# A change to a kernel

A Trainium2 kernel in Tile for eight cores. Each change is traced through the code before it is run; then its result is given, and at the end why.

## The inputs

From the reference program:

~~~python
D_MODEL = 2048
BATCH = 1
SEQ = 256
DEPTH = 1
RWKV_WIDTH = 1024
RWKV_HEAD_DIM = 64
RWKV_HEADS = RWKV_WIDTH // RWKV_HEAD_DIM
DECAY_LORA = 64
ICLR_LORA = 64
GN_EPS = 64e-5
MOBA_WIDTH = 1024
MOBA_HEAD_DIM = 64
MOBA_HEADS = MOBA_WIDTH // MOBA_HEAD_DIM
MOBA_BLOCK = 256
MOBA_TOPK = 3
QUERY_CHUNK = 16
RMS_EPS = 1e-6
NEG_INF = -1e30
IN_SPLITS = (RWKV_WIDTH, RWKV_WIDTH, RWKV_WIDTH, RWKV_WIDTH, DECAY_LORA, ICLR_LORA,
             MOBA_WIDTH, MOBA_WIDTH, MOBA_WIDTH, MOBA_WIDTH, D_MODEL, D_MODEL)
IN_COLS = 4 * RWKV_WIDTH + DECAY_LORA + ICLR_LORA + 4 * MOBA_WIDTH + 2 * D_MODEL
kernel_name = "hybrid_rwkv7_moba_gated_block"
_first_inputs = setup_float32
_narrow_inputs = setup_float32
~~~

The reference program's inputs, by name, type and shape, before any split over the cores:

~~~text
x: bfloat16 [1, 256, 2048]
norm_w: bfloat16 [1, 2048]
w_in: bfloat16 [1, 2048, 12416]
mu_r: bfloat16 [1, 1024]
mu_k: bfloat16 [1, 1024]
mu_v: bfloat16 [1, 1024]
mu_w: bfloat16 [1, 64]
mu_a: bfloat16 [1, 64]
w0: bfloat16 [1, 1024]
w_decay_up: bfloat16 [1, 64, 1024]
a0: bfloat16 [1, 1024]
w_iclr_up: bfloat16 [1, 64, 1024]
k_k: bfloat16 [1, 1024]
k_a: bfloat16 [1, 1024]
r_k: bfloat16 [1, 1024]
gn_w: bfloat16 [1, 1024]
gn_b: bfloat16 [1, 1024]
q_norm_w: bfloat16 [1, 64]
k_norm_w: bfloat16 [1, 64]
w_proj_rwkv: bfloat16 [1, 1024, 2048]
w_proj_moba: bfloat16 [1, 1024, 2048]
w_out: bfloat16 [1, 2048, 2048]
~~~

## The kernel

This version passes the check below.

~~~python
import contextlib
import numpy as np
import ml_dtypes
import concourse.bass as bass
import concourse.tile as tile
from concourse import mybir
ALL8 = ("core_a", "core_b", "hbm")
BF = mybir.dt.bfloat16
F32 = mybir.dt.float32
I32 = mybir.dt.int32
U16 = mybir.dt.uint16
AL = mybir.AluOpType
AF = mybir.ActivationFunctionType
AX = mybir.AxisListType
T = 256
KT = 16
CDEC = float(np.exp(-0.5))
def input_shard_spec():
    spec = {}
    for n in ("mu_r", "mu_k", "mu_v", "w0", "a0", "k_k", "k_a", "r_k", "gn_w", "gn_b"):
        spec[n] = (None, ALL8)
    for n in ("w_decay_up", "w_iclr_up", "w_proj_rwkv", "w_proj_moba", "w_out"):
        spec[n] = (None, None, ALL8)
    return spec
def _consts():
    i = np.arange(128)
    blk = (i[:, None] // 64) == (i[None, :] // 64)
    eye = np.eye(128)
    ii = i % 64
    j = np.arange(64)
    low = (j[None, :] < ii[:, None]) * 1.0
    upp = (j[None, :] > ii[:, None]) * 1.0
    c = [
        eye,
        eye - blk / 64.0,
        blk * 1.0,
        (i[:, None] < i[None, :]) * 1.0,
        (i[:, None] <= i[None, :]) * 1.0,
        (i[:, None] <= i[None, :]) * 1.0,
        low, upp, low, upp,
        np.where(i[None, :] > i[:, None], -1e30, 0.0),
        (j[None, :] == ii[:, None]) * 1.0,
        np.zeros((128, 64)),
    ]
    return np.concatenate(c, axis=1).astype(ml_dtypes.bfloat16)
def kernel(tc, ins, outs):
    nc = tc.nc
    out = outs[0]
    V, S, G, P = nc.vector, nc.scalar, nc.gpsimd, nc.tensor
    pid = nc.sync.partition_id()
    x = ins["x"][0]
    win = ins["w_in"][0].rearrange("(kt p) n -> p kt n", p=128)
    cdram = nc.inline_tensor(_consts(), name="kconsts")
    with (
        tc.sbuf_pool(name="sb", bufs=1) as sb,
        tc.sbuf_pool(name="lv", bufs=3) as lv,
        tc.psum_pool(name="ps", bufs=1) as ps,
    ):
        def st(shape, dt, name):
            return sb.tile(shape, dt, name=name)
        def pmm(shape, name, dt=F32):
            return ps.tile(shape, dt, name=name, tag="mm", bufs=2)
        def pc(shape, name, dt=F32):
            return ps.tile(shape, dt, name=name, tag="c", bufs=2)
        def pt(shape, name, dt=F32):
            return ps.tile(shape, dt, name=name, tag="t", bufs=2)
        yb_loc = st([128, T], BF, "yb_loc")
        yb_all = st([128, 8, T], BF, "yb_all")
        ya_loc = [st([128, 128], BF, f"ya_loc{h}") for h in range(2)]
        ya_all = [st([128, 8, 128], BF, f"ya_all{h}") for h in range(2)]
        m_loc = [st([128, 2, 128], BF, f"m_loc{h}") for h in range(2)]
        m_all = [st([128, 8, 2, 128], BF, f"m_all{h}") for h in range(2)]
        o_pieces = {(c, a): (st([128, n], BF, f"o_loc{c}{a}"), st([128, 8, n], BF, f"o_all{c}{a}"))
                    for c, a, n in ((0, 0, 256), (1, 0, 256))}
        shared = [yb_all, *ya_all, *m_all, *(p[1] for p in o_pieces.values())]
        with tc.collective(
            replica_groups=[list(range(8))], shared_outs=[t[:] for t in shared], sems=7
        ) as cc:
            sem_of = dict(zip([id(t) for t in shared], cc.sems))
            def gather(dst, src, pat):
                sem = sem_of[id(dst)]
                inc = cc.remote_dma_broadcast_einops(dst[:], src[:], remote_sem=sem, repeat=pat)
                cc.wait_inc(sem, inc, acquire=[dst[:]])
            warm = st([128, 8], F32, "warm")
            V.memset(warm[:], 0.0)
            zer = st([128, 384], BF, "zer")
            V.memset(zer[:], 0.0)
            rowsA = st([16, 128], BF, "rowsA")
            rowsB = st([8, 128], BF, "rowsB")
            V.memset(rowsB[:], 0.0)
            rowsC = st([8, 128], BF, "rowsC")
            V.memset(rowsC[:], 0.0)
            xs = st([128, 2, 2048], BF, "xs")
            ident = st([128, 128], BF, "ident")
            cst = st([128, 9, 128], BF, "cst")
            cent, ones_b, causal, eye64 = cst[:, 0], cst[:, 1], cst[:, 7], cst[:, 8, 0:64]
            upper, blk64 = cst[:, 2:5].bitcast(U16), cst[:, 5:7].bitcast(U16)
            wup = st([128, 128], BF, "wup")
            early = ("w0", "a0", "mu_l", "mu_k", "k_k", "k_a")
            late = ("mu_r", "r_k", "mu_v", "gn_w", "gn_b", "q_norm_w", "k_norm_w")
            def vrow(eng, n):
                t, i = (rowsB, early.index(n)) if n in early else (rowsC, late.index(n))
                if n in ("q_norm_w", "k_norm_w"):
                    eng.dma_start(out=t[i:i + 1, :].rearrange("p (a b) -> p a b", a=2),
                                  in_=ins[n][0:1, :].unsqueeze(1).broadcast_to([1, 2, 64]))
                elif n == "mu_l":
                    eng.dma_start(out=t[i:i + 1, 0:64], in_=ins["mu_w"][0:1, :])
                    eng.dma_start(out=t[i:i + 1, 64:128], in_=ins["mu_a"][0:1, :])
                else:
                    eng.dma_start(out=t[i:i + 1, :], in_=ins[n][0:1, :])
            def wload(name, base, width, dyn=True, cut=1):
                t = st([128, KT, width], BF, name)
                for i in range(cut):
                    ks = slice(i * KT // cut, (i + 1) * KT // cut)
                    src = win[:, ks, bass.ds(pid * width + base, width)] if dyn else win[:, ks, base:base + width]
                    nc.sync.dma_start(out=t[:, ks], in_=src)
                return t
            S.dma_start(out=rowsA[:], in_=ins["norm_w"][0].rearrange("(a b) -> a b", b=128))
            S.dma_start(out=ident[:], in_=cdram[:, 0:128])
            S.activation(out=warm[:], in_=warm[:], func=AF.Exp)
            for h in range(2):
                for tt in range(2):
                    nc.sync.dma_start(out=xs[:, tt, h * 1024:(h + 1) * 1024],
                                      in_=x[tt * 128:(tt + 1) * 128, h * 1024:(h + 1) * 1024])
            vrow(S, "mu_l")
            for n in ("w0", "a0"):
                vrow(G, n)
            w_l = st([128, KT, 128], BF, "w_l")
            for h in range(2):
                ks = slice(8 * h, 8 * h + 8)
                nc.sync.dma_start(out=w_l[:, ks], in_=win[:, ks, 4096:4224])
                for n in (("mu_k", "k_k", "k_a"), ())[h]:
                    vrow(nc.sync, n)
            G.dma_start(out=wup[0:64, :], in_=ins["w_decay_up"][0])
            G.dma_start(out=wup[64:128, :], in_=ins["w_iclr_up"][0])
            w_k = wload("w_k", 1024, 128, cut=4)
            for n in ("mu_r", "r_k"):
                vrow(nc.sync, n)
            cview = cdram[:, 128:1280].rearrange("p (a b) -> p a b", b=128)
            nc.sync.dma_start(out=cst[:, 0:2], in_=cview[:, 0:2])
            w_gb = st([128, KT, 256], BF, "w_gb")
            for h in range(2):
                ks = slice(8 * h, 8 * h + 8)
                nc.sync.dma_start(out=w_gb[:, ks], in_=win[:, ks, bass.ds(pid * 256 + 10368, 256)])
                if h == 0:
                    nc.sync.dma_start(out=cst[:, 2:9], in_=cview[:, 2:9])
                for n in (("mu_v",), ("gn_w", "gn_b", "q_norm_w", "k_norm_w"))[h]:
                    vrow(nc.sync, n)
            w_r = wload("w_r", 0, 128)
            w_v = wload("w_v", 2048, 128)
            w_q = wload("w_q", 4224, 128)
            w_kq = wload("w_kq", 5248, 128)
            w_za = wload("w_za", 3072, 128)
            w_vq = wload("w_vq", 6272, 128)
            w_zb = wload("w_zb", 7296, 128)
            w_ga = wload("w_ga", 8320, 256)
            w_m = st([128, 8, 256], BF, "w_m")
            nc.sync.dma_start(out=w_m[:], in_=ins["w_proj_moba"][0].rearrange("(kt p) n -> p kt n", p=128))
            w_r2 = st([128, 8, 256], BF, "w_r2")
            nc.sync.dma_start(out=w_r2[:], in_=ins["w_proj_rwkv"][0].rearrange("(kt p) n -> p kt n", p=128))
            w_o = st([128, KT, 256], BF, "w_o")
            nc.sync.dma_start(out=w_o[:], in_=ins["w_out"][0].rearrange("(kt p) n -> p kt n", p=128))
            xo = st([128, 2, 256], BF, "xo")
            nc.sync.dma_start(out=xo[:], in_=x[:, bass.ds(pid * 256, 256)].rearrange("(tt p) f -> p tt f", p=128))
            nhalf = st([128, 8], F32, "nhalf")
            V.memset(nhalf[:], -0.5)
            PE, DVE, ACT, POOL = (mybir.EngineType.PE, mybir.EngineType.DVE, mybir.EngineType.Activation,
                                  mybir.EngineType.Pool)
            order = contextlib.ExitStack()
            order.enter_context(tc.manual_schedule(engines={PE}))
            head = contextlib.ExitStack()
            head.enter_context(tc.manual_schedule(engines={DVE, ACT, POOL}))
            X = ps.tile([128, 3, 2, 64], F32, name="X", tag="X", bufs=1)
            for _ in range(11):
                P.matmul(X[:].rearrange("p a b c -> p (a b c)"), lhsT=zer[:, 0:128], rhs=zer[:], start=True,
                         stop=False, skip_group_check=True)
            ones = st([128, 128], F32, "ones")
            G.memset(ones[:], 1.0)
            one = st([128, T], F32, "one")
            G.memset(one[:], 1.0)
            cs = st([128, T + 1], F32, "cs")
            G.memset(cs[:, 0:1], 0.0)
            ss = st([128, 2, 2], F32, "ss")
            sqj = st([128, 2, 1024], BF, "sqj")
            def sumsq(eng, tt, h):
                sl = xs[:, tt, 1024 * h:1024 * h + 1024]
                if eng is S:
                    S.activation(out=sqj[:, 0], in_=sl, func=AF.Square, accum_out=ss[:, tt, h:h + 1])
                else:
                    V.tensor_tensor_reduce(out=sqj[:, 1], in0=sl, in1=sl, scale=1.0, scalar=0.0,
                                           op0=AL.mult, op1=AL.add, accum_out=ss[:, tt, h:h + 1])
            def rsqrt_pool(src, n, scale, eps, name):
                v = st([128, n], F32, f"{name}_v")
                V.tensor_scalar(out=v[:], in0=src, scalar1=scale, scalar2=eps, op0=AL.mult, op1=AL.add)
                r = st([128, n], F32, f"{name}_r")
                G.tensor_tensor(out=r[:], in0=v[:], in1=nhalf[:, 0:n], op=AL.pow)
                return r
            def rsqrt_dve(v, n, name):
                r = st([128, n], F32, f"{name}_r")
                t = st([128, n], F32, f"{name}_t")
                V.tensor_scalar(out=r[:].bitcast(I32), in0=v[:].bitcast(I32), scalar1=-0.5, scalar2=1597463007.0,
                                op0=AL.mult, op1=AL.add)
                for _ in range(2):
                    V.tensor_tensor(out=t[:], in0=r[:], in1=r[:], op=AL.mult)
                    V.scalar_tensor_tensor(out=t[:], in0=t[:], scalar=-0.5, in1=v[:], op0=AL.mult, op1=AL.mult)
                    V.scalar_tensor_tensor(out=r[:], in0=t[:], scalar=1.5, in1=r[:], op0=AL.add, op1=AL.mult)
                return r
            sumsq(V, 0, 0)
            sumsq(S, 1, 0)
            vpsA = pc([128, 16], "vpsA", BF)
            P.transpose(out=vpsA[:], in_=rowsA[:], identity=ident[0:16, 0:16])
            gv = st([128, 16], F32, "gv")
            V.tensor_copy(out=gv[:], in_=vpsA[:])
            hT = [None] * KT
            def transposed(q, eng):
                tp = (pc, pmm, pt)[q % 3]([128, 2, T], f"tp{q}")
                for tt in range(2):
                    for j in range(2):
                        kt = q * 2 + j
                        P.matmul(tp[:, j, tt * 128:(tt + 1) * 128], lhsT=xs[:, tt, kt * 128:(kt + 1) * 128],
                                 rhs=ident[:], start=True, stop=True)
                ht = st([128, 2, T], BF, f"hT{q}")
                if eng is S:
                    for j in range(2):
                        S.activation(out=ht[:, j], in_=tp[:, j], func=AF.Copy,
                                     scale=gv[:, 2 * q + j:2 * q + j + 1])
                else:
                    V.tensor_tensor(out=ht[:], in0=tp[:],
                                    in1=gv[:, 2 * q:2 * q + 2].unsqueeze(2).broadcast_to([128, 2, T]), op=AL.mult)
                hT[2 * q:2 * q + 2] = [ht[:, 0], ht[:, 1]]
            for q in range(4):
                transposed(q, V)
            sumsq(S, 0, 1)
            sumsq(S, 1, 1)
            for q, eng in ((4, V), (5, S), (6, S), (7, V)):
                transposed(q, eng)
            vx = st([128, 2], F32, "vx")
            G.tensor_tensor(out=vx[:], in0=ss[:, :, 0], in1=ss[:, :, 1], op=AL.add)
            G.tensor_scalar(out=vx[:], in0=vx[:], scalar1=1.0 / 2048, scalar2=1e-6, op0=AL.mult, op1=AL.add)
            rstd = st([128, 2], F32, "rstd")
            G.tensor_tensor(out=rstd[:], in0=vx[:], in1=nhalf[:, 0:2], op=AL.pow)
            def proj(w, name, c0=0):
                acc = pmm([128, T], name)
                for kt in range(KT):
                    P.matmul(acc[:], lhsT=w[:, kt, c0:c0 + 128], rhs=hT[kt], start=kt == 0, stop=kt == KT - 1)
                    yield
                return acc
            def proj_tok(w, name):
                acc = pmm([128, 2, 128], name)
                for kt in range(KT):
                    for tt in range(2):
                        P.matmul(acc[:, tt], lhsT=hT[kt][:, tt * 128:(tt + 1) * 128], rhs=w[:, kt],
                                 start=kt + tt == 0, stop=kt == KT - 1, skip_group_check=True)
                    yield
                return acc
            def scaled(acc, name):
                p = st([128, T], F32, f"p_{name}")
                V.tensor_tensor(out=p[:], in0=acc[:], in1=rB[:], op=AL.mult)
                return p
            def shifted(acc, dst, name, omu, mu):
                p = scaled(acc, name)
                V.tensor_scalar(out=dst[:], in0=p[:], scalar1=omu, scalar2=None, op0=AL.mult)
                V.scalar_tensor_tensor(out=dst[:, 1:T], in0=p[:, 0:T - 1], scalar=mu, in1=dst[:, 1:T],
                                       op0=AL.mult, op1=AL.add)
            def advance(gen, n):
                for _ in range(n):
                    next(gen)
            def finished(gen):
                while True:
                    try:
                        next(gen)
                    except StopIteration as e:
                        return e.value
            thb = st([128, 2, T], F32, "th_gb")
            tha = st([128, 2, T], F32, "th_ga")
            def do_gb():
                accs = [pmm([128, T], f"acc_gb{cg}") for cg in range(2)]
                for half in range(2):
                    for cg in range(2):
                        for kt in range(8 * half, 8 * half + 8):
                            P.matmul(accs[cg][:], lhsT=w_gb[:, kt, cg * 128:cg * 128 + 128], rhs=hT[kt],
                                     start=kt == 0, stop=kt == KT - 1)
                            yield
                        if half:
                            p = scaled(accs[cg], f"gb{cg}")
                            S.activation(out=thb[:, cg], in_=p[:], func=AF.Tanh, scale=0.5)
            def do_ga():
                for cg in range(2):
                    p = scaled((yield from proj(w_ga, f"acc_ga{cg}", cg * 128)), f"ga{cg}")
                    S.activation(out=tha[:, cg], in_=p[:], func=AF.Tanh, scale=0.5)
            rS, rk = st([128, T], F32, "rS"), st([128, T], BF, "rk")
            qkw = st([128, 1], F32, "qkw")
            def do_r():
                vecC = columns(rowsC, 1)
                col.update({n: vecC[:, i:i + 1] for i, n in enumerate(late)})
                one_minus("mu_r", "mu_v")
                G.tensor_tensor(out=qkw[:], in0=col["q_norm_w"], in1=col["k_norm_w"], op=AL.mult)
                acc = yield from proj(w_r, "acc_r")
                shifted(acc, rS, "rS", om["mu_r"][:], col["mu_r"])
                V.tensor_tensor(out=RA[:, :, 1], in0=rS[:].rearrange("p (c t) -> p c t", c=2), in1=Ei[:, :, 1:129],
                                op=AL.mult)
                V.scalar_tensor_tensor(out=rk[:], in0=rS[:], scalar=col["r_k"], in1=k2[:], op0=AL.mult, op1=AL.mult)
            vS = st([128, T], BF, "vS")
            def do_v():
                acc = yield from proj(w_v, "acc_v")
                shifted(acc, vS, "vS", om["mu_v"][:], col["mu_v"])
            ms = st([128, 8], F32, "ms")
            raws = []
            def do_tok(i, nm, w):
                acc = yield from proj_tok(w, f"acc_{nm}")
                rw = st([128, 4, 64], F32, f"raw_{nm}")
                S.copy(out=rw[:], in_=acc[:].rearrange("p a (h d) -> p (a h) d", h=2))
                sq_ = st([128, 4, 64], F32, f"sq_{nm}")
                G.tensor_tensor(out=sq_[:], in0=rw[:], in1=rw[:], op=AL.mult)
                V.tensor_reduce(out=ms[:, 4 * i:4 * i + 4], in_=sq_[:], axis=AX.X, op=AL.add)
                raws.append(rw)
            zs, gz = st([128, T], F32, "zs"), st([128, T], F32, "gz")
            def do_za():
                p = scaled((yield from proj(w_za, "acc_za")), "za")
                thz = st([128, T], F32, "thz")
                S.activation(out=thz[:], in_=p[:], func=AF.Tanh, scale=0.5)
                V.scalar_tensor_tensor(out=zs[:], in0=thz[:], scalar=1.0, in1=p[:], op0=AL.add, op1=AL.mult)
                S.activation(out=gz[:], in_=zs[:], func=AF.Copy, scale=col["gn_w"])
            vB = st([128, 2, 128], BF, "vB")
            def do_vq():
                acc = yield from proj_tok(w_vq, "vacc")
                for tt in range(2):
                    S.activation(out=vB[:, tt], in_=acc[:, tt], func=AF.Copy, scale=rstd[:, tt:tt + 1])
            zsb = st([128, T], F32, "zsb")
            def do_zb():
                p = scaled((yield from proj(w_zb, "acc_zb")), "zb")
                thzb = st([128, T], F32, "thzb")
                S.activation(out=thzb[:], in_=p[:], func=AF.Tanh, scale=0.5)
                V.scalar_tensor_tensor(out=zsb[:], in0=thzb[:], scalar=1.0, in1=p[:], op0=AL.add, op1=AL.mult)
            jobs = [("gb", do_gb()), ("r", do_r()), ("v", do_v()), ("q", do_tok(0, "q", w_q)),
                    ("k", do_tok(1, "k", w_kq)), ("za", do_za()), ("vq", do_vq()), ("zb", do_zb()), ("ga", do_ga())]
            def fill(n):
                while n and jobs:
                    try:
                        next(jobs[0][1])
                        n -= 1
                    except StopIteration:
                        jobs.pop(0)
            def need(name):
                while any(nm == name for nm, _ in jobs):
                    finished(jobs.pop(0)[1])
            def columns(rows, n):
                vps = (pc, pt)[n]([128, 8], f"vps{n}", BF)
                P.transpose(out=vps[:], in_=rows[:], identity=ident[0:8, 0:8])
                vec = st([128, 8], F32, f"vec{n}")
                V.tensor_copy(out=vec[:], in_=vps[:])
                return vec
            gl = proj(w_l, "acc_l")
            advance(gl, 12)
            rps = pt([128, T], "rps")
            for tt in range(2):
                dg = st([128, 128], F32, f"dg{tt}")
                V.tensor_scalar(out=dg[:], in0=ident[:], scalar1=rstd[:, tt:tt + 1], scalar2=None, op0=AL.mult)
                P.matmul(rps[:, tt * 128:(tt + 1) * 128], lhsT=ones[:], rhs=dg[:], start=True, stop=True)
            rB = st([128, T], F32, "rB")
            S.copy(out=rB[:], in_=rps[:])
            vec = columns(rowsB, 0)
            col = {n: vec[:, i:i + 1] for i, n in enumerate(early)}
            om = {}
            def one_minus(*ns):
                for n in ns:
                    om[n] = st([128, 1], F32, f"om_{n}")
                    G.tensor_scalar(out=om[n][:], in0=col[n], scalar1=-1.0, scalar2=1.0, op0=AL.mult, op1=AL.add)
            one_minus("mu_l")
            hw = st([128, 2], F32, "hw")
            G.tensor_scalar(out=hw[:], in0=vec[:, 0:2], scalar1=0.5, scalar2=None, op0=AL.mult)
            one_minus("mu_k")
            kkh = st([128, 1], F32, "kkh")
            G.tensor_scalar(out=kkh[:], in0=col["k_k"], scalar1=-0.5, scalar2=None, op0=AL.mult)
            ka = st([128, 2], F32, "ka")
            G.tensor_scalar(out=ka[:, 0:1], in0=col["k_a"], scalar1=0.5, scalar2=None, op0=AL.mult)
            G.tensor_scalar(out=ka[:, 1:2], in0=col["k_a"], scalar1=-0.5, scalar2=1.0, op0=AL.mult, op1=AL.add)
            NA0 = [st([128, 2, 2, 64], BF, f"NA0{h}") for h in range(2)]
            for h in range(2):
                G.memset(NA0[h][:], 0.0)
            acc = finished(gl)
            xl = st([128, T], F32, "xl")
            shifted(acc, xl, "xl", om["mu_l"][:], col["mu_l"])
            xwa = st([128, T], BF, "xwa")
            S.activation(out=xwa[0:64], in_=xl[0:64], func=AF.Tanh)
            V.tensor_copy(out=xwa[64:128], in_=xl[64:128])
            gk = proj(w_k, "acc_k")
            advance(gk, 12)
            ups = pc([128, T], "ups")
            P.matmul(ups[:], lhsT=wup[0:64, :], rhs=xwa[0:64, :], start=True, stop=True)
            aps_ = pc([128, T], "aps_")
            P.matmul(aps_[:], lhsT=wup[64:128, :], rhs=xwa[64:128, :], start=True, stop=True)
            acc = finished(gk)
            tu = st([128, T], F32, "tu")
            S.activation(out=tu[:], in_=ups[:], func=AF.Tanh, scale=0.5, bias=hw[:, 0:1])
            ta = st([128, T], F32, "ta")
            S.activation(out=ta[:], in_=aps_[:], func=AF.Tanh, scale=0.5, bias=hw[:, 1:2])
            kf = st([128, T], F32, "kf")
            G.tensor_scalar(out=kf[:], in0=ta[:], scalar1=ka[:, 0:1], scalar2=ka[:, 1:2], op0=AL.mult, op1=AL.add)
            M0 = [[st([128, 3, 128], BF, f"M0{c}{h}") for h in range(2)] for c in range(2)]
            for h in range(2):
                for c in range(2):
                    G.memset(M0[c][h][:], 0.0)
            V.tensor_tensor_scan(out=cs[:, 1:T + 1], data0=one[:], data1=tu[:], initial=0.0, op0=AL.add, op1=AL.add)
            refs = st([128, 5], F32, "refs")
            kS = st([128, T], F32, "kS")
            pk = scaled(acc, "kS")
            V.tensor_scalar(out=refs[:, 0:2], in0=cs[:, 64:193:128], scalar1=CDEC / 2, scalar2=None, op0=AL.mult)
            V.tensor_scalar(out=refs[:, 2:4], in0=cs[:, 64:193:128], scalar1=-CDEC / 2, scalar2=None, op0=AL.mult)
            V.tensor_scalar(out=kS[:], in0=pk[:], scalar1=om["mu_k"][:], scalar2=None, op0=AL.mult)
            V.scalar_tensor_tensor(out=kS[:, 1:T], in0=pk[:, 0:T - 1], scalar=col["mu_k"], in1=kS[:, 1:T],
                                   op0=AL.mult, op1=AL.add)
            Ei = st([128, 2, 129], F32, "Ei")
            En = st([128, 2, 128], F32, "En")
            def e_pos(c):
                S.activation(out=Ei[:, c], in_=cs[:, c * 128:c * 128 + 129], func=AF.Exp, scale=-CDEC / 2,
                             bias=refs[:, c:c + 1])
            def e_neg(c):
                S.activation(out=En[:, c], in_=cs[:, c * 128 + 1:c * 128 + 129], func=AF.Exp, scale=CDEC / 2,
                             bias=refs[:, 2 + c:3 + c])
            e_pos(0)
            e_pos(1)
            ksq = st([128, T], BF, "ksq")
            S.activation(out=ksq[:], in_=kS[:], func=AF.Square, scale=col["k_k"])
            e_neg(0)
            e_neg(1)
            b2 = st([128, T], F32, "b2")
            V.scalar_tensor_tensor(out=b2[:], in0=ta[:], scalar=1.0, in1=kS[:], op0=AL.add, op1=AL.mult)
            kss = pc([128, 2, 2], "kss")
            fill(5)
            for c in range(2):
                P.matmul(kss[:, c], lhsT=ksq[:, c * 128:(c + 1) * 128], rhs=ones_b[:, ::64], start=True, stop=True)
            kmx = st([128, 4], F32, "kmx")
            V.tensor_scalar(out=kmx[:], in0=kss[:].rearrange("p a b -> p (a b)"), scalar1=1e-24, scalar2=None,
                            op0=AL.max)
            rec = st([128, 4, 64], BF, "rec")
            V.reciprocal(out=kmx[:], in_=kmx[:])
            V.tensor_copy(out=rec[:], in_=kmx[:].unsqueeze(2).broadcast_to([128, 4, 64]))
            RA = st([128, 2, 2, 128], BF, "RA")
            V.scalar_tensor_tensor(out=RA[:, :, 0], in0=kS[:].rearrange("p (c t) -> p c t", c=2), scalar=col["k_k"],
                                   in1=Ei[:, :, 0:128], op0=AL.mult, op1=AL.mult)
            fill(4)
            rbc = pc([128, 2, 128], "rbc")
            for c in range(2):
                P.matmul(rbc[:, c], lhsT=rec[:, 2 * c:2 * c + 2].rearrange("p a b -> p (a b)"), rhs=ident[:], start=True,
                         stop=True)
            P.matmul(X[:, 2], lhsT=RA[:, 1, 0], rhs=ident[:], start=False, stop=False, skip_group_check=True)
            b3 = st([128, 2, 128], F32, "b3")
            V.scalar_tensor_tensor(out=b3[:], in0=b2[:].rearrange("p (c t) -> p c t", c=2), scalar=kkh[:], in1=rbc[:],
                                   op0=AL.mult, op1=AL.mult)
            Bt = st([128, 2, 128], BF, "Bt")
            V.tensor_tensor(out=Bt[:], in0=b3[:], in1=En[:], op=AL.mult)
            fill(6)
            lo, hi = slice(0, 64), slice(64, 128)
            N21 = st([64, 2, 2, 64], BF, "N21")
            pAs = []
            for h in range(2):
                hs = slice(h * 64, h * 64 + 64)
                pA = pc([128, 2, 3, 64], f"pA{h}")
                for c in range(2):
                    for bs in (lo, hi):
                        P.matmul(pA[bs, c, 0], lhsT=RA[hs, c, 0, bs], rhs=Bt[hs, c, bs], start=True, stop=True)
                        P.matmul(pA[bs, c, 1], lhsT=Bt[hs, c, bs], rhs=RA[hs, c, 0, bs], start=True, stop=True)
                    P.matmul(pA[lo, c, 2], lhsT=Bt[hs, c, lo], rhs=RA[hs, c, 0, hi], start=True, stop=True)
                V.copy_predicated(out=NA0[h][:], mask=blk64.rearrange("p c (k j) -> p c k j", k=2), data=pA[:, :, 0:2])
                pAs.append(pA)
            Zp = ps.tile([128, 2, 2, 64], F32, name="Zp", tag="Z", bufs=1)
            Z1 = st([128, 2, 2, 64], BF, "Z1")
            for h in range(2):
                V.tensor_copy(out=N21[:, h], in_=pAs[h][lo, :, 2])
            for h in range(2):
                V.tensor_tensor(out=Z1[:, h], in0=NA0[h][:, :, 1], in1=eye64.unsqueeze(1).broadcast_to([128, 2, 64]),
                                op=AL.add)
            S.activation(out=refs[:, 4:5], in_=refs[:, 1:2], func=AF.Exp, scale=-1.0, bias=refs[:, 0:1])
            head.close()
            k2 = st([128, T], F32, "k2")
            Kt = st([128, 2, 128], BF, "Kt")
            NA = NA0
            Zs = Z1
            for lev in range(6):
                nx = [None, None]
                if lev < 5:
                    k = 2 if lev < 4 else 1
                    for h in range(2):
                        fill(1)
                        sq = pc([128, 2, 2, 64], f"sq{lev}{h}")
                        nx[h] = lv.tile([128, 2, 2, 64], BF, name=f"NA{lev + 1}_{h}", tag=f"NA{h}")
                        for c in range(2):
                            for bs in (lo, hi):
                                P.matmul(sq[bs, c, 0], lhsT=NA[h][bs, c, 1], rhs=NA[h][bs, c, 0], start=True, stop=True)
                                if k == 2:
                                    P.matmul(sq[bs, c, 1], lhsT=NA[h][bs, c, 0], rhs=NA[h][bs, c, 1], start=True,
                                             stop=True)
                        if h:
                            V.tensor_copy(out=nx[h][:, :, 0:k], in_=sq[:, :, 0:k])
                        else:
                            S.copy(out=nx[h][:, :, 0:k], in_=sq[:, :, 0:k])
                if lev == 0:
                    P.matmul(Zp[:], lhsT=ident[:], rhs=Z1[:], start=True, stop=False, skip_group_check=True)
                    V.tensor_tensor(out=k2[:], in0=kf[:], in1=kS[:], op=AL.mult)
                    V.tensor_tensor(out=Kt[:], in0=k2[:].rearrange("p (c t) -> p c t", c=2), in1=En[:], op=AL.mult)
                if lev > 1:
                    Zs = lv.tile([128, 2, 2, 64], BF, name=f"Zs{lev}", tag="Zs")
                    S.copy(out=Zs[:], in_=Zp[:])
                if lev:
                    if lev == 5:
                        fill(4)
                    for h in range(2):
                        for c in range(2):
                            for bs in (lo, hi):
                                P.matmul(Zp[bs, h, c], lhsT=NA[h][bs, c, 0], rhs=Zs[bs, h, c], start=False,
                                         stop=lev == 5, skip_group_check=True)
                NA = nx
            Zf = st([128, 2, 2, 64], BF, "Zf")
            S.copy(out=Zf[:], in_=Zp[:])
            need("r")
            fill(2)
            tkp = pt([128, 2, 128], "tkp", BF)
            P.transpose(out=tkp[:, 0], in_=Bt[:, 0], identity=ident[:])
            P.transpose(out=tkp[:, 1], in_=Kt[:, 0], identity=ident[:])
            tok = st([128, 2, 128], BF, "tok")
            S.copy(out=tok[:], in_=tkp[:])
            fill(4)
            for c in range(2):
                for h in range(2):
                    hs = slice(h * 64, h * 64 + 64)
                    pp = pt([128, 3, 128], f"pp{c}{h}")
                    P.matmul(pp[:, 0:2], lhsT=Kt[hs, c], rhs=RA[hs, c], start=True, stop=True)
                    P.matmul(pp[:, 2], lhsT=Bt[hs, c], rhs=RA[hs, c, 1], start=True, stop=True)
                    V.copy_predicated(out=M0[c][h][:], mask=upper, data=pp[:])
                    fill(2)
            need("v")
            fill(8)
            vcp = pt([128, 2, 128], "vcp")
            for c in range(2):
                P.matmul(vcp[:, c], lhsT=vS[:, c * 128:(c + 1) * 128], rhs=cent, start=True, stop=True)
            Vc = st([128, 2, 128], BF, "Vc")
            S.copy(out=Vc[:], in_=vcp[:])
            Up = ps.tile([128, 3, 2, 64], F32, name="Up", tag="Z", bufs=1)
            P.matmul(Up[:].rearrange("p a b c -> p (a b c)"), lhsT=zer[:, 0:128], rhs=zer[:], start=True, stop=False,
                     skip_group_check=True)
            bps = pt([128, T], "bps")
            P.matmul(bps[:], lhsT=ones_b, rhs=rk[:], start=True, stop=True)
            fill(3)
            for c in range(2):
                for h in range(2):
                    P.matmul(X[:, c, h], lhsT=M0[c][h][:, 0], rhs=Vc[:, c, h * 64:h * 64 + 64], start=False,
                             stop=False, skip_group_check=True)
            Gs = st([128, 3, 2, 64], BF, "Gs")
            U = st([128, 3, 2, 64], BF, "U")
            def evac(dst, src, bs):
                S.copy(out=dst[bs], in_=src[bs])
            for bs in (lo, hi):
                evac(Gs, X, bs)
                fill(4)
                for h in range(2):
                    P.matmul(Up[bs, 0, h], lhsT=Zf[bs, h, 0], rhs=Gs[bs, 0, h], start=False, stop=True,
                             skip_group_check=True)
                for h in range(2):
                    P.matmul(Up[bs, 1:3, h], lhsT=Zf[bs, h, 1], rhs=Gs[bs, 1:3, h], start=False, stop=bs is lo,
                             skip_group_check=True)
                evac(U, Up, bs)
                fill(4)
                if bs is lo:
                    for h in range(2):
                        P.matmul(X[hi, 0, h], lhsT=N21[:, h, 0], rhs=U[lo, 0, h], start=False, stop=True,
                                 skip_group_check=True)
                    for h in range(2):
                        P.matmul(X[hi, 1:3, h], lhsT=N21[:, h, 1], rhs=U[lo, 1:3, h], start=False, stop=True,
                                 skip_group_check=True)
            w1p = pc([128, 128], "w1p", BF)
            P.transpose(out=w1p[:], in_=U[:, 2].rearrange("p a b -> p (a b)"), identity=ident[:])
            W1T = st([128, 128], BF, "W1T")
            S.copy(out=W1T[:], in_=w1p[:])
            spm = pc([128, 128], "spm")
            P.matmul(spm[:], lhsT=tok[:, 1], rhs=Vc[:, 0], start=True, stop=False)
            P.matmul(spm[:], lhsT=tok[:, 0], rhs=U[:, 0], start=False, stop=True)
            Sbd = st([128, 128], BF, "Sbd")
            V.scalar_tensor_tensor(out=Sbd[:], in0=spm[:], scalar=refs[:, 4:5], in1=ones_b, op0=AL.mult, op1=AL.mult)
            fill(4)
            P.matmul(Up[:, 1], lhsT=W1T[:], rhs=Sbd[:], start=False, stop=True, skip_group_check=True)
            U1 = st([128, 2, 64], BF, "U1")
            V.tensor_copy(out=U1[:], in_=Up[:, 1])
            Us = [U[:, 0], U1[:]]
            def Ymm(c):
                Y = pc([128, 2, 64], f"Y{c}")
                if c:
                    P.matmul(Y[:], lhsT=RA[:, 1, 1], rhs=Sbd[:], start=True, stop=False, skip_group_check=True)
                for h in range(2):
                    hs = slice(h * 64, h * 64 + 64)
                    P.matmul(Y[:, h], lhsT=M0[c][h][:, 1], rhs=Vc[:, c, hs], start=c == 0, stop=False,
                             skip_group_check=True)
                    P.matmul(Y[:, h], lhsT=M0[c][h][:, 2], rhs=Us[c][:, h], start=False, stop=True,
                             skip_group_check=True)
                ysq = st([128, 64], BF, f"ysq{c}")
                yss = st([128, 2], F32, f"yss{c}")
                for h in range(2):
                    S.activation(out=ysq[:], in_=Y[:, h], func=AF.Square, accum_out=yss[:, h:h + 1])
                yr = rsqrt_pool(yss[:], 2, 1.0 / 64, 64e-5, f"yr{c}")
                yn = st([128, 2, 64], BF, f"yn{c}")
                V.tensor_tensor(out=yn[:], in0=Y[:], in1=yr[:].unsqueeze(2).broadcast_to([128, 2, 64]), op=AL.mult)
                return yn
            yn0 = Ymm(0)
            fill(4)
            yn1 = Ymm(1)
            need("k")
            ev = st([128, 8], F32, "ev")
            V.tensor_scalar(out=ev[:].rearrange("p (i t h) -> p i t h", i=2, t=2),
                            in0=vx[:].unsqueeze(1).unsqueeze(3).broadcast_to([128, 2, 2, 2]), scalar1=1e-6,
                            scalar2=None, op0=AL.mult)
            V.scalar_tensor_tensor(out=ev[:], in0=ms[:], scalar=1.0 / 64, in1=ev[:], op0=AL.mult, op1=AL.add)
            rr = rsqrt_dve(ev, 8, "rr")
            nts = []
            for i, nm in enumerate(("q", "k")):
                nt = st([128, 4, 64], BF, f"nt_{nm}")
                V.tensor_tensor(out=nt[:], in0=raws[i][:],
                                in1=rr[:, 4 * i:4 * i + 4].unsqueeze(2).broadcast_to([128, 4, 64]), op=AL.mult)
                nts.append(nt)
            need("za")
            bon = st([128, T], F32, "bon")
            V.tensor_tensor(out=bon[:], in0=bps[:], in1=vS[:], op=AL.mult)
            bz = st([128, T], F32, "bz")
            V.scalar_tensor_tensor(out=bz[:], in0=bon[:], scalar=col["gn_b"], in1=zs[:], op0=AL.add, op1=AL.mult)
            qk = []
            for nm, nt in zip("qk", nts):
                tp_ = pt([128, 2, 128], f"tp_{nm}", BF)
                for tt in range(2):
                    P.transpose(out=tp_[:, tt], in_=nt[:, 2 * tt:2 * tt + 2].rearrange("p a b -> p (a b)"),
                                identity=ident[:])
                o_ = st([128, T], BF, f"o_{nm}")
                if nm == "q":
                    S.activation(out=o_[:], in_=tp_[:].rearrange("p a b -> p (a b)"), func=AF.Copy, scale=qkw[:])
                else:
                    S.copy(out=o_[:], in_=tp_[:].rearrange("p a b -> p (a b)"))
                qk.append(o_)
            qn, kn = qk
            def ya_out(c, yn):
                ytp = pc([128, 128], f"ytp{c}", BF)
                P.transpose(out=ytp[:], in_=yn[:].rearrange("p a b -> p (a b)"), identity=ident[:])
                cl = slice(c * 128, (c + 1) * 128)
                y1 = st([128, 128], F32, f"y1{c}")
                V.tensor_tensor(out=y1[:], in0=ytp[:], in1=gz[:, cl], op=AL.mult)
                V.tensor_tensor(out=ya_loc[c][:], in0=y1[:], in1=bz[:, cl], op=AL.add)
                gather(ya_all[c], ya_loc[c], "R p f -> S p R f")
            ya_out(0, yn0)
            fill(5)
            pes = []
            for h in range(2):
                hs = slice(h * 64, h * 64 + 64)
                sp = pt([128, 384], f"sp{h}")
                P.matmul(sp[:, 0:128], lhsT=qn[hs, 0:128], rhs=kn[hs, 0:128], start=True, stop=False)
                P.matmul(sp[:, 0:128], lhsT=ident[:], rhs=causal, start=False, stop=True)
                P.matmul(sp[:, 128:384], lhsT=qn[hs, 128:256], rhs=kn[hs, 0:256], start=True, stop=False,
                         skip_group_check=True)
                P.matmul(sp[:, 256:384], lhsT=ident[:], rhs=causal, start=False, stop=True, skip_group_check=True)
                mx = st([128, 2], F32, f"mx{h}")
                V.reduce_max(out=mx[:, 0:1], in_=sp[:, 0:128], axis=AX.X)
                V.reduce_max(out=mx[:, 1:2], in_=sp[:, 128:384], axis=AX.X)
                nm_ = st([128, 2], F32, f"nm{h}")
                V.tensor_scalar(out=nm_[:], in0=mx[:], scalar1=-0.125, scalar2=None, op0=AL.mult)
                pe = st([128, 384], BF, f"pe{h}")
                sm = st([128, 2], F32, f"sm{h}")
                S.activation(out=pe[:, 0:128], in_=sp[:, 0:128], func=AF.Exp, scale=0.125, bias=nm_[:, 0:1],
                             accum_out=sm[:, 0:1])
                S.activation(out=pe[:, 128:384], in_=sp[:, 128:384], func=AF.Exp, scale=0.125, bias=nm_[:, 1:2],
                             accum_out=sm[:, 1:2])
                rc = st([128, 2], F32, f"rc{h}")
                V.reciprocal(out=rc[:], in_=sm[:])
                V.tensor_scalar(out=pe[:, 0:128], in0=pe[:, 0:128], scalar1=rc[:, 0:1], scalar2=None, op0=AL.mult)
                V.tensor_scalar(out=pe[:, 128:384], in0=pe[:, 128:384], scalar1=rc[:, 1:2], scalar2=None, op0=AL.mult)
                pes.append(pe)
            fill(4)
            ya_out(1, yn1)
            fill(14)
            PTs = st([128, 2, 3, 128], BF, "PTs")
            for h in range(2):
                fill(3)
                ptp = pt([128, 3, 128], f"ptp{h}", BF)
                for j in range(3):
                    P.transpose(out=ptp[:, j], in_=pes[h][:, j * 128:(j + 1) * 128], identity=ident[:])
                V.tensor_copy(out=PTs[:, h], in_=ptp[:])
            need("vq")
            fill(6)
            oP = pt([128, T], "oP")
            for h in range(2):
                hs = slice(h * 64, h * 64 + 64)
                P.matmul(oP[hs, 0:256], lhsT=vB[:, 0, hs], rhs=PTs[:, h, 0:2], start=True, stop=False,
                         skip_group_check=True)
                P.matmul(oP[hs, 128:256], lhsT=vB[:, 1, hs], rhs=PTs[:, h, 2], start=False, stop=True,
                         skip_group_check=True)
            need("zb")
            V.tensor_tensor(out=yb_loc[:], in0=oP[:], in1=zsb[:], op=AL.mult)
            gather(yb_all, yb_loc, "R p f -> S p R f")
            need("ga")
            for c in range(2):
                cl = slice(c * 128, (c + 1) * 128)
                pa = pt([128, 2, 128], f"pa{c}")
                for cg in range(2):
                    for r in range(8):
                        P.matmul(pa[:, cg], lhsT=w_r2[:, r, cg * 128:(cg + 1) * 128], rhs=ya_all[c][:, r],
                                 start=r == 0, stop=r == 7)
                tA = st([128, 2, 128], F32, f"tA{c}")
                V.scalar_tensor_tensor(out=tA[:], in0=tha[:, :, cl], scalar=1.0, in1=pa[:], op0=AL.add, op1=AL.mult)
                for cg in range(2):
                    pb = (pmm, pc)[c]([128, 128], f"pb{c}{cg}")
                    for r in range(8):
                        P.matmul(pb[:], lhsT=w_m[:, r, cg * 128:(cg + 1) * 128], rhs=yb_all[:, r, cl],
                                 start=r == 0, stop=r == 7)
                    tB = st([128, 128], F32, f"tB{c}{cg}")
                    V.scalar_tensor_tensor(out=tB[:], in0=thb[:, cg, cl], scalar=1.0, in1=pb[:], op0=AL.add,
                                           op1=AL.mult)
                    V.tensor_tensor(out=m_loc[c][:, cg], in0=tA[:, cg], in1=tB[:], op=AL.add)
                gather(m_all[c], m_loc[c], "R p a f -> S p R a f")
            wrm = ps.tile([128, 256], F32, name="wrm", tag="X", bufs=1)
            for _ in range(9):
                P.matmul(wrm[:], lhsT=zer[:, 0:128], rhs=zer[:, 0:256], start=True, stop=True)
            for c in range(2):
                po = pmm([128, 256], f"po{c}")
                for r in range(8):
                    for cg in range(2):
                        P.matmul(po[:], lhsT=m_all[c][:, r, cg], rhs=w_o[:, 2 * r + cg],
                                 start=r + cg == 0, stop=r == 7 and cg == 1)
                ol, oa = o_pieces[c, 0]
                V.scalar_tensor_tensor(out=ol[:], in0=po[:], scalar=0.25, in1=xo[:, c], op0=AL.mult, op1=AL.add)
                gather(oa, ol, "R p f -> S p R f")
                nc.sync.dma_start(out=out[0, c * 128:(c + 1) * 128, :].rearrange("p (r f) -> p r f", r=8),
                                  in_=oa[:])
            order.close()
~~~

## The check

Each version is built for the chip and then run in the instruction-level simulator with its race detector on. The run must end, and the outputs must be finite and agree with the reference within bounds. A version can fail by a data race, a semaphore race, a deadlock, NaN or inf, wrong values, a read of memory that it has not written, or a refusal by the build. The simulator fills memory that was never written with NaN and refuses most reads of bytes that still belong to an earlier tile. Tile gives a tile its slot at its first write; tiles of one tag take their slots in the order in which the code first writes them, while other ready work may be reordered; a deadlock over slots is found when the kernel is built.

## Change 1, to the kernel above

~~~diff
--- before.py
+++ after.py
@@ -125,14 +125,14 @@
             vrow(S, "mu_l")
             for n in ("w0", "a0"):
                 vrow(G, n)
+            G.dma_start(out=wup[0:64, :], in_=ins["w_decay_up"][0])
+            G.dma_start(out=wup[64:128, :], in_=ins["w_iclr_up"][0])
             w_l = st([128, KT, 128], BF, "w_l")
             for h in range(2):
                 ks = slice(8 * h, 8 * h + 8)
                 nc.sync.dma_start(out=w_l[:, ks], in_=win[:, ks, 4096:4224])
                 for n in (("mu_k", "k_k", "k_a"), ())[h]:
                     vrow(nc.sync, n)
-            G.dma_start(out=wup[0:64, :], in_=ins["w_decay_up"][0])
-            G.dma_start(out=wup[64:128, :], in_=ins["w_iclr_up"][0])
             w_k = wload("w_k", 1024, 128, cut=4)
             for n in ("mu_r", "r_k"):
                 vrow(nc.sync, n)
@@ -212,8 +212,11 @@
             gv = st([128, 16], F32, "gv")
             V.tensor_copy(out=gv[:], in_=vpsA[:])
             hT = [None] * KT
+            def pz(shape, name, dt=F32):
+                return ps.tile(shape, dt, name=name, tag="Z", bufs=1)
+            TPS = (pc, pmm, pt, pt, pc, pz, pc, pt)
             def transposed(q, eng):
-                tp = (pc, pmm, pt)[q % 3]([128, 2, T], f"tp{q}")
+                tp = TPS[q]([128, 2, T], f"tp{q}")
                 for tt in range(2):
                     for j in range(2):
                         kt = q * 2 + j
@@ -291,7 +294,7 @@
             rS, rk = st([128, T], F32, "rS"), st([128, T], BF, "rk")
             qkw = st([128, 1], F32, "qkw")
             def do_r():
-                vecC = columns(rowsC, 1)
+                vecC = columns(columns_pe(rowsC, 1), 1)
                 col.update({n: vecC[:, i:i + 1] for i, n in enumerate(late)})
                 one_minus("mu_r", "mu_v")
                 G.tensor_tensor(out=qkw[:], in0=col["q_norm_w"], in1=col["k_norm_w"], op=AL.mult)
@@ -344,22 +347,30 @@
             def need(name):
                 while any(nm == name for nm, _ in jobs):
                     finished(jobs.pop(0)[1])
-            def columns(rows, n):
+            def idle(n):
+                for _ in range(n):
+                    P.matmul(X[:].rearrange("p a b c -> p (a b c)"), lhsT=zer[:, 0:128], rhs=zer[:], start=False,
+                             stop=False, skip_group_check=True)
+            def columns_pe(rows, n):
                 vps = (pc, pt)[n]([128, 8], f"vps{n}", BF)
                 P.transpose(out=vps[:], in_=rows[:], identity=ident[0:8, 0:8])
+                return vps
+            def columns(vps, n):
                 vec = st([128, 8], F32, f"vec{n}")
                 V.tensor_copy(out=vec[:], in_=vps[:])
                 return vec
             gl = proj(w_l, "acc_l")
-            advance(gl, 12)
+            advance(gl, 9)
+            vps0 = columns_pe(rowsB, 0)
             rps = pt([128, T], "rps")
+            advance(gl, 3)
             for tt in range(2):
                 dg = st([128, 128], F32, f"dg{tt}")
-                V.tensor_scalar(out=dg[:], in0=ident[:], scalar1=rstd[:, tt:tt + 1], scalar2=None, op0=AL.mult)
+                S.activation(out=dg[:], in_=ident[:], func=AF.Copy, scale=rstd[:, tt:tt + 1])
                 P.matmul(rps[:, tt * 128:(tt + 1) * 128], lhsT=ones[:], rhs=dg[:], start=True, stop=True)
             rB = st([128, T], F32, "rB")
             S.copy(out=rB[:], in_=rps[:])
-            vec = columns(rowsB, 0)
+            vec = columns(vps0, 0)
             col = {n: vec[:, i:i + 1] for i, n in enumerate(early)}
             om = {}
             def one_minus(*ns):
@@ -401,10 +412,10 @@
             for h in range(2):
                 for c in range(2):
                     G.memset(M0[c][h][:], 0.0)
+            kS = st([128, T], F32, "kS")
+            pk = scaled(acc, "kS")
             V.tensor_tensor_scan(out=cs[:, 1:T + 1], data0=one[:], data1=tu[:], initial=0.0, op0=AL.add, op1=AL.add)
             refs = st([128, 5], F32, "refs")
-            kS = st([128, T], F32, "kS")
-            pk = scaled(acc, "kS")
             V.tensor_scalar(out=refs[:, 0:2], in0=cs[:, 64:193:128], scalar1=CDEC / 2, scalar2=None, op0=AL.mult)
             V.tensor_scalar(out=refs[:, 2:4], in0=cs[:, 64:193:128], scalar1=-CDEC / 2, scalar2=None, op0=AL.mult)
             V.tensor_scalar(out=kS[:], in0=pk[:], scalar1=om["mu_k"][:], scalar2=None, op0=AL.mult)
@@ -427,7 +438,9 @@
             b2 = st([128, T], F32, "b2")
             V.scalar_tensor_tensor(out=b2[:], in0=ta[:], scalar=1.0, in1=kS[:], op0=AL.add, op1=AL.mult)
             kss = pc([128, 2, 2], "kss")
+            idle(4)
             fill(5)
+            idle(2)
             for c in range(2):
                 P.matmul(kss[:, c], lhsT=ksq[:, c * 128:(c + 1) * 128], rhs=ones_b[:, ::64], start=True, stop=True)
             kmx = st([128, 4], F32, "kmx")
@@ -453,21 +466,19 @@
             fill(6)
             lo, hi = slice(0, 64), slice(64, 128)
             N21 = st([64, 2, 2, 64], BF, "N21")
-            pAs = []
+            pN = pt([64, 2, 2, 64], "pN")
             for h in range(2):
                 hs = slice(h * 64, h * 64 + 64)
-                pA = pc([128, 2, 3, 64], f"pA{h}")
+                pA = pc([128, 2, 2, 64], f"pA{h}")
                 for c in range(2):
                     for bs in (lo, hi):
                         P.matmul(pA[bs, c, 0], lhsT=RA[hs, c, 0, bs], rhs=Bt[hs, c, bs], start=True, stop=True)
                         P.matmul(pA[bs, c, 1], lhsT=Bt[hs, c, bs], rhs=RA[hs, c, 0, bs], start=True, stop=True)
-                    P.matmul(pA[lo, c, 2], lhsT=Bt[hs, c, lo], rhs=RA[hs, c, 0, hi], start=True, stop=True)
-                V.copy_predicated(out=NA0[h][:], mask=blk64.rearrange("p c (k j) -> p c k j", k=2), data=pA[:, :, 0:2])
-                pAs.append(pA)
+                    P.matmul(pN[:, h, c], lhsT=Bt[hs, c, lo], rhs=RA[hs, c, 0, hi], start=True, stop=True)
+                V.copy_predicated(out=NA0[h][:], mask=blk64.rearrange("p c (k j) -> p c k j", k=2), data=pA[:])
+            S.copy(out=N21[:], in_=pN[:])
             Zp = ps.tile([128, 2, 2, 64], F32, name="Zp", tag="Z", bufs=1)
             Z1 = st([128, 2, 2, 64], BF, "Z1")
-            for h in range(2):
-                V.tensor_copy(out=N21[:, h], in_=pAs[h][lo, :, 2])
             for h in range(2):
                 V.tensor_tensor(out=Z1[:, h], in0=NA0[h][:, :, 1], in1=eye64.unsqueeze(1).broadcast_to([128, 2, 64]),
                                 op=AL.add)
@@ -514,13 +525,13 @@
             Zf = st([128, 2, 2, 64], BF, "Zf")
             S.copy(out=Zf[:], in_=Zp[:])
             need("r")
-            fill(2)
+            fill(3)
             tkp = pt([128, 2, 128], "tkp", BF)
             P.transpose(out=tkp[:, 0], in_=Bt[:, 0], identity=ident[:])
             P.transpose(out=tkp[:, 1], in_=Kt[:, 0], identity=ident[:])
             tok = st([128, 2, 128], BF, "tok")
             S.copy(out=tok[:], in_=tkp[:])
-            fill(4)
+            fill(9)
             for c in range(2):
                 for h in range(2):
                     hs = slice(h * 64, h * 64 + 64)
@@ -528,9 +539,9 @@
                     P.matmul(pp[:, 0:2], lhsT=Kt[hs, c], rhs=RA[hs, c], start=True, stop=True)
                     P.matmul(pp[:, 2], lhsT=Bt[hs, c], rhs=RA[hs, c, 1], start=True, stop=True)
                     V.copy_predicated(out=M0[c][h][:], mask=upper, data=pp[:])
-                    fill(2)
+                    fill(4)
             need("v")
-            fill(8)
+            fill(2)
             vcp = pt([128, 2, 128], "vcp")
             for c in range(2):
                 P.matmul(vcp[:, c], lhsT=vS[:, c * 128:(c + 1) * 128], rhs=cent, start=True, stop=True)
@@ -541,6 +552,8 @@
                      skip_group_check=True)
             bps = pt([128, T], "bps")
             P.matmul(bps[:], lhsT=ones_b, rhs=rk[:], start=True, stop=True)
+            bon = st([128, T], F32, "bon")
+            V.tensor_tensor(out=bon[:], in0=bps[:], in1=vS[:], op=AL.mult)
             fill(3)
             for c in range(2):
                 for h in range(2):
@@ -617,10 +630,21 @@
                                 in1=rr[:, 4 * i:4 * i + 4].unsqueeze(2).broadcast_to([128, 4, 64]), op=AL.mult)
                 nts.append(nt)
             need("za")
-            bon = st([128, T], F32, "bon")
-            V.tensor_tensor(out=bon[:], in0=bps[:], in1=vS[:], op=AL.mult)
+            fill(2)
             bz = st([128, T], F32, "bz")
             V.scalar_tensor_tensor(out=bz[:], in0=bon[:], scalar=col["gn_b"], in1=zs[:], op0=AL.add, op1=AL.mult)
+            def ya_out(c, yn):
+                ytp = pc([128, 128], f"ytp{c}", BF)
+                P.transpose(out=ytp[:], in_=yn[:].rearrange("p a b -> p (a b)"), identity=ident[:])
+                cl = slice(c * 128, (c + 1) * 128)
+                y1 = st([128, 128], F32, f"y1{c}")
+                V.tensor_tensor(out=y1[:], in0=ytp[:], in1=gz[:, cl], op=AL.mult)
+                V.tensor_tensor(out=ya_loc[c][:], in0=y1[:], in1=bz[:, cl], op=AL.add)
+                gather(ya_all[c], ya_loc[c], "R p f -> S p R f")
+            ya_out(0, yn0)
+            fill(4)
+            ya_out(1, yn1)
+            fill(4)
             qk = []
             for nm, nt in zip("qk", nts):
                 tp_ = pt([128, 2, 128], f"tp_{nm}", BF)
@@ -634,16 +658,7 @@
                     S.copy(out=o_[:], in_=tp_[:].rearrange("p a b -> p (a b)"))
                 qk.append(o_)
             qn, kn = qk
-            def ya_out(c, yn):
-                ytp = pc([128, 128], f"ytp{c}", BF)
-                P.transpose(out=ytp[:], in_=yn[:].rearrange("p a b -> p (a b)"), identity=ident[:])
-                cl = slice(c * 128, (c + 1) * 128)
-                y1 = st([128, 128], F32, f"y1{c}")
-                V.tensor_tensor(out=y1[:], in0=ytp[:], in1=gz[:, cl], op=AL.mult)
-                V.tensor_tensor(out=ya_loc[c][:], in0=y1[:], in1=bz[:, cl], op=AL.add)
-                gather(ya_all[c], ya_loc[c], "R p f -> S p R f")
-            ya_out(0, yn0)
-            fill(5)
+            fill(6)
             pes = []
             for h in range(2):
                 hs = slice(h * 64, h * 64 + 64)
@@ -669,9 +684,7 @@
                 V.tensor_scalar(out=pe[:, 0:128], in0=pe[:, 0:128], scalar1=rc[:, 0:1], scalar2=None, op0=AL.mult)
                 V.tensor_scalar(out=pe[:, 128:384], in0=pe[:, 128:384], scalar1=rc[:, 1:2], scalar2=None, op0=AL.mult)
                 pes.append(pe)
-            fill(4)
-            ya_out(1, yn1)
-            fill(14)
+            fill(16)
             PTs = st([128, 2, 3, 128], BF, "PTs")
             for h in range(2):
                 fill(3)
~~~

### Trace

1. The diff, hunk by hunk.
 - The two `wup` loads on the GpSimd queue move ahead of `w_l`.
 - `TPS` re-tags the eight `tp` tiles as c, mm, t, t, c, Z, c, t; `pz` is new on tag Z.
 - `columns` is split into `columns_pe` (transpose) and `columns` (copy), and `do_r` follows.
 - `idle` is new and writes X.
 - `vps0` is written after nine `acc_l` steps, and `dg` moves to ScalarE.
 - `kS`/`pk` move before the scan.
 - `idle(4)` and `idle(2)` surround `fill(5)`.
 - `pN` is new on tag t; `pA` shrinks to [128,2,2,64]; `N21` is copied by ScalarE.
 - Fill counts change; `bon` moves up to `bps`; `ya_out` moves before `qk`.

2. The loads. `wup` is allocated above both positions, and its first reader is the `ups` matmul. Tile tracks the DMA writes, so the move changes only queue order on GpSimd. Closed.

3. PSUM tags. Banks: mm 2, c 2, t 2, Z 1, X 1, eight in all, as before. `tp5` is [128,2,256] fp32, 2048 bytes, exactly one bank on Z.
 - Tag c: `vpsA` s0, `tp0` s1, `tp4` s0, `tp6` s1, `vps0` s0, `ups` s1, `aps_` s0.
 - Tag t: `tp2` s0, `tp3` s1, `tp7` s0, `rps` s1, `pN` s0, then `vps1`, `tkp`.
 - Tag Z: `tp5`, `Zp`, `Up`.

 Can a manual queue wait on itself? `tp6` waits for VectorE's `tp0` copy, `tp7` for its `tp2` copy, and `Zp` for ScalarE's `tp5` copy. None of those copies depends on a later TensorE instruction. `vps0` needs `tp4` evacuated, and the VectorE copy stands before `tp7`'s copy. `aps_` needs the `vec` copy, which needs only the `vps0` transpose. No cycle.

4. `dg` on ScalarE: `S.activation(out=dg[:], in_=ident[:], func=AF.Copy, scale=rstd[...])`. A bf16 input, an fp32 output and a [128,1] fp32 scale are legal for ACTIVATE. The ACT order is `tp5`, `tp6`, `dg0`, `dg1`, `rB`. `rB` waits on two TensorE matmuls that need only `dg` and `ones`. `advance(gl, 9)` covers kt 0 to 8 and `advance(gl, 3)` covers 9 to 11, so the twelve steps are preserved. Closed.

5. `idle`: `start=False` with zero operands over X's 384 columns. The eleven opening matmuls used `start=True` over the same columns, so X holds zeros with its written bits set. Six more additions of zero leave zeros. `X[:, 2]` is accumulated later, in TensorE order, by a K=128 matmul like the idle ones. No ScalarE read of X occurs until `evac(Gs, X, bs)`. The values survive.

6. `pk` before the scan. `pk` reads `acc_k`, complete after `finished(gk)`, and `rB`. The scan reads `tu` and `one`. `kS` is allocated and written before its readers. `acc_gb1` needs the slot of `acc_k`, first written at gb step 9; `pk` frees it and waits on nothing from gb. Closed.

7. Fill counts against Python names. Before `need("r")`, fills total 5+4+6+10+4 = 29 of gb's 32, so `do_r` starts at `need("r")`, with `k2`, `RA` and `Ei` already bound. Afterwards 3+9+16 = 28 gives v 16 and q 12; `vS` is written before `vcp`. Next 2+3+16 brings q to 16, k to 16 and za to 1, then 4+4 gives za 9. `need("za")` finishes `zs` and `gz` before `bz` and `ya_out`. Then 2+4+4+6 gives vq 16, and `fill(16)` finishes vq and runs zb; `need` covers the rest. Nothing is read before its write.

8. Moved `bon` and `ya_out`. `bon` reads `bps` and `vS`, both written above it, and frees its t slot earlier. `ya_out(1, yn1)` uses a `yn1` already built, and both gathers keep their own destination and semaphore through `sem_of`. Closed.

9. `pN` by hand. It is [64,2,2,64] fp32, 1024 bytes, one bank, partitions 0–63. Every matmul is `P.matmul(pN[:, h, c], lhsT=Bt[hs, c, lo], rhs=RA[hs, c, 0, hi], start=True, stop=True)`.
 - h=0: operands on partitions 0–63, row tile 0, outputs in columns 0–127 of the bank.
 - h=1: operands on partitions 64–127, row tile 64, outputs in columns 128–255 of the same bank and the same quadrants 0 and 1.

 Do the four `start=True` writes spoil each other's data? Their columns are disjoint, nothing accumulates, and only bits are cleared. The layout [h, c] matches `N21[:, h, c]`, so the values would be right.

10. What orders the h=0 writes against the h=1 writes of `pN`? Before, column block 2 lived in `pA{h}`, one bank per h, so each bank saw one row tile. `ups` and `aps_`, `pp{c}{h}` and `sp{h}` also keep one 64-row tile apart from the other. In `Zp`, `sq` and `Up`, row tile and output quadrant move together through `bs`.

 Now the TensorE queue reads `pN[:,0,1]` on row tile 0, four `pA1` matmuls on row tile 64, then `pN[:,1,0]` on row tile 64. The Trainium skill's PSUM page says different row tiles may not access one bank at the same time, that software must synchronise them, and that such writes to one bank and quadrant raise a collision. Its TensorE page states that matmuls on different row groups run concurrently.

11. Does a wait stand between them? `pA1` takes `rbc`'s c slot, freed by the `b3` read that already precedes `Bt`, so it brings no wait on h=0. The VectorE `copy_predicated` of `pA0` is not awaited by TensorE before the h=1 matmuls. `pN` is one tile, and Tile gives two TensorE instructions queue order only. The four `pA1` matmuls put some time between the nearest pair, and completion is in program order, but neither makes the h=1 write wait for the end of the h=0 write. The question stays open as a missing order.

12. Weighing. Tags, deadlock, values and first writes close. The one place that remains is `pN`, with unordered writes from row tiles 0 and 64 into one bank and two quadrants. It is present on every schedule, though the intervening matmuls could separate the pair in time if only actual overlap counts. The forecast is a PSUM bank conflict reported as a data race, with moderate confidence.

Verdict before the run: it fails with a data race (chance of passing: 35 in 100).

### Result

The version failed with a data race.

~~~text
concourse.bass_interp.WorkerRaceCondition: Worker process crashed during simulation: 1 (exit code 1), 2 (exit code 1), 3 (exit code 1), 4 (exit code 1), 5 (exit code 1), 6 (exit code 1), 7 (exit code 1), 8 (exit code 1)
Worker 1 raised bass_rust.PsumBankConflict: PSUM bank conflict (core 0): PE WRITE(pN_452) and the earlier PE WRITE(pN_452) both use PSUM bank 5, partitions 0-31, and nothing orders them: the earlier instruction is PE instruction #232 and engine PE is only synchronized with PE instructions through #198. PSUM collision: two Tensor Engine matmuls from different row tiles (stationary operands at SBUF partitions 0 and 64, tiling mode 64x64) write the same PSUM bank quadrant (partitions 0-63 and 0-63) without ordering. The PE array runs different row tiles of one tiling mode concurrently; on trn2 th [cut]
Prior Instruction I-463 :  PE Matmult out=[dt.float32@pN_452_set+64:[[256, 64], [1, 64]]] in=[dt.bfloat16@RA_431_set+320:[[512, 64], [1, 64]], dt.bfloat16@Bt_443_set+128:[[256, 64], [1, 64]]] start_tensor_calc=True stop_tensor_calc=True tile_size=(64, 64) tile_position=(0, 0) ldweights=False  layer=timed_kernel
Current Instruction I-470 :  PE Matmult out=[dt.float32@pN_452_set+128:[[256, 64], [1, 64]]] in=[dt.bfloat16@RA_431_set+32832:[[512, 64], [1, 64]], dt.bfloat16@Bt_443_set+16384:[[256, 64], [1, 64]]] start_tensor_calc=True stop_tensor_calc=True tile_size=(64, 64) tile_position=(64, 0) ldweights=False  layer=timed_kernel
Prior Instruction Traceback:
File "kernel.py", line 477, in kernel
P.matmul(pN[:, h, c], lhsT=Bt[hs, c, lo], rhs=RA[hs, c, 0, hi], start=True, stop=True)
Current Instruction Traceback:
File "kernel.py", line 477, in til
~~~

## Trying a fix

Steps 10 and 11 found it: I-463 writes `pN[:, 0, 1]` from row tile 0, I-470 `pN[:, 1, 0]` from row tile 64, both in bank 5; the earlier is PE #232, synchronisation reaches #198. Each `h` needs its own PSUM tile.

~~~diff
--- before.py
+++ after.py
@@ -467,15 +467,15 @@
             lo, hi = slice(0, 64), slice(64, 128)
             N21 = st([64, 2, 2, 64], BF, "N21")
-            pN = pt([64, 2, 2, 64], "pN")
             for h in range(2):
                 hs = slice(h * 64, h * 64 + 64)
                 pA = pc([128, 2, 2, 64], f"pA{h}")
+                pN = pt([64, 2, 64], f"pN{h}")
                 for c in range(2):
                     for bs in (lo, hi):
                         P.matmul(pA[bs, c, 0], lhsT=RA[hs, c, 0, bs], rhs=Bt[hs, c, bs], start=True, stop=True)
                         P.matmul(pA[bs, c, 1], lhsT=Bt[hs, c, bs], rhs=RA[hs, c, 0, bs], start=True, stop=True)
-                    P.matmul(pN[:, h, c], lhsT=Bt[hs, c, lo], rhs=RA[hs, c, 0, hi], start=True, stop=True)
+                    P.matmul(pN[:, c], lhsT=Bt[hs, c, lo], rhs=RA[hs, c, 0, hi], start=True, stop=True)
                 V.copy_predicated(out=NA0[h][:], mask=blk64.rearrange("p c (k j) -> p c k j", k=2), data=pA[:])
-            S.copy(out=N21[:], in_=pN[:])
+                S.copy(out=N21[:, h], in_=pN[:])
             Zp = ps.tile([128, 2, 2, 64], F32, name="Zp", tag="Z", bufs=1)
             Z1 = st([128, 2, 2, 64], BF, "Z1")
~~~

`pN0` and `pN1` are live together in the two t slots, hence in different banks, each written from one row tile. They take the slots of `tp7` and `rps`, whose readers stand earlier; `vps1` and `tkp` then wait for the two ScalarE copies, which need no later TensorE work. The bank total stays eight, and later t tiles only change parity. The remaining risk is a fault that the early stop hid. Chance of passing: 86 in 100.

The patched version passed the check.

The run confirms the cure: with `pN0` and `pN1` in separate t slots, each bank receives `pN` writes from one row tile, and the check passes; the patched version was not run on a chip. It adds one ScalarE copy and holds both t slots at once, so the t slot beside a single `pN` is given up. The rest of the change stands.

## Why change 1 failed

The deciding rule is the Trainium skill's, from its PSUM page: different row tiles must not access one bank at the same time, and software has to order them; queue order is no such order. Before the change, block 2 of each `pA{h}` kept each head in its own bank.

On a chip the PSUM page gives error 1004 at four or more columns (64 here) when such writes overlap. Whether these overlap was not run.

The trace in hindsight. Steps 9 to 11 decided it: they named the very pair the message prints, with the four `pA1` matmuls between. The first result settles step 11's open doubt: the checker demands an order, and spacing by `pA1` is none.

Step 4 is false in "two TensorE matmuls that need only `dg` and `ones`": `rps` also takes the t slot that `tp3` held (step 3's own list), so it also depends on VectorE's copy of `tp3`, which the earlier `acc_l` steps on `hT[6]` and `hT[7]` already await. Step 2 is false in "the move changes only queue order on GpSimd": no GpSimd instruction stands between the old and new places of the `wup` loads, so that queue keeps its order (`w0`, `a0`, then `wup`) and only their place in the code against the `nc.sync` loads changes. No verdict rested on either.

The fill counts recount correctly: 29 of gb's 32, then 28, 21, 8, 16 and 16. The patched version's pass shows no deadlock and no read before its write with the tags and fills of steps 3 and 7, and one more t tile than step 3 lists; it does not prove the counts themselves.

To carry over. When outputs of matmuls that contract over only part of the 128 rows (64 here) are gathered into one PSUM tile, check the start partition of each stationary operand: writes from different row tiles of one tiling mode (partitions 0 and 64, mode 64x64 here) into one bank and quadrant need a wait, an explicit drain or separate tiles, since TensorE queue order is not enough.
